# A change to a kernel

A Trainium2 kernel in raw Bass. Each change is traced through the code before it is run; then its result is given, and at the end why.

## The inputs

From the reference program:

~~~python
D_MODEL = 2048
BATCH = 1
SEQ = 1024
DEPTH = 1
CHUNK = 64
Q_BLOCK = 128
N_MIXERS = 4
BRANCH = D_MODEL
EPS = 1e-6
NEG_INF = -1e30
DIFF_V_DIM = 256
DIFF_HEADS = BRANCH // DIFF_V_DIM
DIFF_QK_DIM = DIFF_V_DIM // 2
BAND_HEAD_DIM = 64
BAND_HEADS = BRANCH // BAND_HEAD_DIM
BAND_PAST_CHUNKS = 8
BAND_PAST = BAND_PAST_CHUNKS * CHUNK
BAND_LEN = BAND_PAST + CHUNK
REL_CLIP = 256
FOX_HEAD_DIM = 128
FOX_HEADS = BRANCH // FOX_HEAD_DIM
POOL_WINDOWS = (2, 4, 8, 16)
POOL_GROUP = BRANCH // len(POOL_WINDOWS)
kernel_name = "hybrid_interleaved_streaming_encoder"
_drawn_inputs = setup_inputs
def setup_inputs(seed: int = 0) -> dict:
    key = jax.random.key(seed)
    ks = jax.random.split(key, 24)
    f32 = jnp.float32
    def nrm(k, shape, scale):
        return jax.random.normal(k, shape, f32) * scale
    D, W = D_MODEL, BRANCH
    return {
        "x": nrm(ks[0], (BATCH, SEQ, D), 1.0),
        "c": nrm(ks[1], (BATCH, D), 1.0),
        "ada_w": nrm(ks[2], (DEPTH, D, 3 * D), 0.5 * D ** -0.5),
        "ada_b": nrm(ks[3], (DEPTH, 3 * D), 0.02),
        "norm_pre": 1.0 + nrm(ks[4], (DEPTH, D), 0.05),
        "norm_post": 1.0 + nrm(ks[5], (DEPTH, D), 0.05),
        "diff_w_in": nrm(ks[6], (D, 4 * W), D ** -0.5),
        "diff_w_out": nrm(ks[7], (W, D), W ** -0.5),
        "diff_lambda_q1": nrm(ks[8], (DIFF_QK_DIM,), 0.1),
        "diff_lambda_k1": nrm(ks[9], (DIFF_QK_DIM,), 0.1),
        "diff_lambda_q2": nrm(ks[10], (DIFF_QK_DIM,), 0.1),
        "diff_lambda_k2": nrm(ks[11], (DIFF_QK_DIM,), 0.1),
        "diff_subln": 1.0 + nrm(ks[12], (DIFF_V_DIM,), 0.05),
        "band_w_in": nrm(ks[13], (D, 4 * W), D ** -0.5),
        "band_w_out": nrm(ks[14], (W, D), W ** -0.5),
        "band_rel_bias": nrm(ks[15], (BAND_HEADS, 2 * REL_CLIP + 1), 0.5),
        "fox_w_in": nrm(ks[16], (D, 4 * W + FOX_HEADS), D ** -0.5),
        "fox_w_out": nrm(ks[17], (W, D), W ** -0.5),
        "fox_forget_bias": 2.0 + nrm(ks[18], (FOX_HEADS,), 0.5),
        "pool_w_in": nrm(ks[19], (D, 2 * W), D ** -0.5),
        "pool_w_out": nrm(ks[20], (W, D), W ** -0.5),
        "pool_group_w": nrm(ks[21], (len(POOL_WINDOWS), POOL_GROUP, POOL_GROUP), POOL_GROUP ** -0.5),
        "pool_scale": 1.0 + nrm(ks[22], (W,), 0.1),
    }
def setup_inputs(seed=0):
    import zlib
    import numpy as np
    out = dict(_drawn_inputs(seed))
    spreads = {}
    factors = {'norm_pre': 3.249,
     'norm_post': 3.669,
     'diff_lambda_q1': 6.293,
     'diff_lambda_k1': 8.0,
     'diff_lambda_q2': 6.444,
     'diff_lambda_k2': 5.28,
     'diff_subln': 4.149}
    for name, (base, spread) in spreads.items():
        noise = np.random.default_rng([zlib.crc32(name.encode()), seed]).standard_normal(out[name].shape)
        drawn = base * np.exp(spread * noise) if base else spread * noise
        out[name] = __import__('jax').numpy.asarray(drawn.astype(out[name].dtype))
    for name, factor in factors.items():
        out[name] = (out[name] * factor).astype(out[name].dtype)
    return out
~~~

## The kernel

This version passes the check below. Parts that the changes do not touch are left out, as marked.

~~~python
from contextlib import ExitStack
import concourse.bass as bass
from concourse import mybir
F32 = mybir.dt.float32
F32R = mybir.dt.float32r
ALU = mybir.AluOpType
ACT = mybir.ActivationFunctionType
AX = mybir.AxisListType
P = 128
EPS = 1e-6
LAMBDA_INIT = 0.8 - 0.6
MASKED = -1e30
CHUNK = 64
def build(nc, x, c, ada_w, ada_b, norm_pre, norm_post, w_in, w_out, lq1, lk1, lq2, lk2, subln, out):
    _, SEQ, D = x.shape
    VD = subln.shape[0]
    HEADS = D // VD
    KT = D // P
    TT = SEQ // P
    HALF = SEQ // 2
    HT = HALF // P
    QKSCALE = float(lq1.shape[0]) ** -0.5
    TG = D // P
    AC = 512
# ... lines 25 to 28 left out
    KP = KT // 2
    KB = KP // 2
    PARTS_IN = 4
    GP = PARTS_IN * HEADS
    NP = 7
    NA = GP * NP
    NALL = 2 * NA
# ... lines 36 to 38 left out
    P1, P2, P6, P5, P7, P3, P4 = range(NP)
    C11, C12, C22, C21 = range(4)
    BLOCK = {P2: C11, P7: C22, P3: C12, P4: C21}
    ORDER = (C11, C22, C12, C21)
    AT = {P2: 0, P7: 1, P3: 2, P4: 3}
# ... lines 44 to 52 left out
    assert PREP0 + 4 * PREP < NA - 14
    GC = HALF
    GROUPS = D // GC
    OUTS = 2 * GROUPS * KT
    REG = OUTS - KT
    END = [(G + 1) * KT - 1 for G in range(2 * GROUPS)]
    STREAM = list(range(REG - KT)) + [u for k in range(KT) for u in (REG - KT + k, REG + k)]
    POS = {u: n for n, u in enumerate(STREAM)}
    SLOTS = [(1, 1, 1), (1, 1, 1), (1, 1, 1), (1, 1, 1), (1, 1, 2), (2, 2, 2), (2, 2, 2), (2, 2, 2)]
    assert sum(map(sum, SLOTS[:HT])) + SLOTS[HT][0] < KT - 2
# ... lines 63 to 69 stand in the diff
    assert END[EARLY] >= sum(map(sum, SLOTS)) > END[EARLY - 1]
    ctx = ExitStack()
    with ctx:
        def sem(name):
            return ctx.enter_context(nc.semaphore(name))
# ... lines 75 to 84 left out
        ident = at("ident", [P, P], F32)
        mhalf = at("mhalf", [P, TT], F32)
        ones = at("ones", [P, P], F32)
        rows = at("rows", [P, P], F32)
        cols = at("cols", [P, P], F32)
        inv_vd = at("inv_vd", [P, 1], F32)
        eps_c = at("eps_c", [P, 1], F32)
        craw = at("craw", [P, TG], F32)
        cexp = at("cexp", [P, TG], F32)
        cact = at("cact", [P, TG], F32)
        mod = at("mod", [P, 3 * KT], F32)
# ... lines 96 to 107 left out
        blk = [at(f"blk{i}", [P, 2, KB, HALF], F32R) for i in range(4)]
        x1_at = [base[0]]
        e0 = at("e0", [P, 2, KB, HALF], F32R)
        e1 = at("e1", [P, 2, KB, HALF], F32R)
# ... lines 112 to 116 left out
        raw = at("raw", [P, 2, KP, 2 * P], F32)
# ... lines 118 to 122 left out
        sums = at("sums", [P, 4, KB, P], F32)
# ... lines 124 to 126 left out
        mod_row = at("mod_row", [P, AC], F32, [cc_at[0]])
# ... lines 128 to 135 left out
        acc0 = at("acc0", [P, AC], F32, [z5_at[0] - (KB * HALF * 4) // KB])
        slotA = blk
        slotB = [e0, e1] + blk[:5]
# ... lines 139 to 143 left out
        h32 = at("h32", [P, 2, SEQ], F32, h32_at)
# ... lines 145 to 186 left out
        ps = ctx.enter_context(nc.psum_tensor("ps", [P, 8, HALF], F32))
        Y, OB, SC, VX = 2, 3, 4, 7
# ... lines 189 to 191 left out
        h_dr = dram("h_dr", [NP, P, 2, KB, HALF])
# ... lines 193 to 203 left out
        ada_used, row_ok, mod_row_ok = sem("ada_used"), sem("row_ok"), sem("mod_row_ok")
        mod_turned = sem("mod_turned")
        consts = sem("consts")
        cols_t, cols_ok = sem("cols_t"), sem("cols_ok")
        lam_p, lam_mm, lam_e, lam_ok = sem("lam_p"), sem("lam_mm"), sem("lam_e"), sem("lam_ok")
        c_e, c_ok = sem("c_e"), sem("c_ok")
        x_sq, x_ss, x_ms, x_rs, x_sc = sem("x_sq"), sem("x_ss"), sem("x_ms"), sem("x_rs"), sem("x_sc")
        acc_ok, acc_sum, mod_mm, mod_ok = sem("acc_ok"), sem("acc_sum"), sem("mod_mm"), sem("mod_ok")
        mod_sum_ok = sem("mod_sum_ok")
        xT_mm, h_ev, h_sum, h_hi = sem("xT_mm"), sem("h_ev"), sem("h_sum"), sem("h_hi")
        h_lo_p, h_lo_d = sem("h_lo_p"), sem("h_lo_d")
        stg_st = [sem("stg_st0"), sem("stg_st1")]
        blk_in = [sem(f"blk_in{i}") for i in range(NP)]
        gp_ok, gp_mm, gp_cp, gp_st = sem("gp_ok"), sem("gp_mm"), sem("gp_cp"), sem("gp_st")
        raw_in = [sem("raw_in0"), sem("raw_in1")]
        s_ok, w_hi_ok, w_ok = sem("s_ok"), sem("w_hi_ok"), sem("w_ok")
        prod, ev_a, ev_d = sem("prod"), sem("ev_a"), sem("ev_d")
# ... lines 221 to 244 left out
        R_B, R_PRE, R_POST, R_SUB, R_LAM = 0, 3 * KT, 4 * KT, 5 * KT, 5 * KT + 2
# ... lines 246 to 278 left out
        def ada_start(s):
            return ada[:, s % ADA_RING] if s % ADA_RING < 4 else ada_more[:, s % ADA_RING - 4]
# ... lines 281 to 305 left out
        def _(sp):
            def load_ada_start(s):
# ... lines 308 to 310 left out
                src = ada_v[:, 2 * r:2 * r + 2]
                for m in range(2):
                    sp.dma_start(ada_start(s)[:, :, m * 256:(m + 1) * 256],
                                 src[:, :, m * D + ch * 256:m * D + (ch + 1) * 256]).then_inc(ada0_in[s % ADA_RING], 16)
            def load_ada(s):
# ... lines 316 to 321 left out
                src = ada_v[:, 2 * r:2 * r + 2]
                if ch < 8:
                    for m in range(2):
                        sp.dma_start(ada[:, buf, :, m * 256:(m + 1) * 256],
                                     src[:, :, m * D + ch * 256:m * D + (ch + 1) * 256]).then_inc(ada_in[buf], 16)
                else:
                    g = 2 * D + (ch - 8) * AC
                    sp.dma_start(ada[:, buf], src[:, :, g:g + AC]).then_inc(ada_in[buf], 32)
            def load_raw(i):
                if i >= 2:
                    sp.wait_ge(w_ok, NP * (i - 2) + P4 + 1)
                k0, n0 = (i // GP) * KP, group_of(i) * 2 * P
                sp.dma_start(raw[:, i % 2], w_in_v[:, k0:k0 + KP, n0:n0 + 2 * P]).then_inc(raw_in[i % 2], 16)
# ... lines 335 to 339 left out
            def load_partial(i, b):
# ... lines 341 to 345 left out
                src = group_of(i), b
                sp.wait_ge(d_st[buffer_of(*src)], 16 * uses[src])
                sp.dma_start(cc[:, buf], d_dr[src[0], b]).then_inc(d_ld[buf], 16)
            def store(i, pi):
                h, part = head_part(i)
                b, o = BLOCK[pi], AT[pi]
                m, half = (0, 0, 1, 1)[b], (0, 1, 1, 0)[b]
# ... lines 353 to 358 left out
                for s, src in enumerate((ev[:, o], cc_low[:, buf])):
                    if part == 2:
                        dst = v_dr[h * SEQ + half * HALF:h * SEQ + (half + 1) * HALF].rearrange("(t p) s d -> p t s d", p=P)
                        sp.dma_start(dst[:, :, s, m * P:(m + 1) * P],
                                     src.rearrange("p (t d) -> p t d", t=HT).bitcast(F32)).then_inc(stored[o], 16)
                    else:
                        sp.dma_start((q_dr, k_dr)[part][h * 4 + m * 2 + s, :, tok], src.bitcast(F32)).then_inc(stored[o], 16)
            def load_qk(h, qb):
# ... lines 367 to 372 left out
                else:
                    sp.wait_ge(prod, NA)
# ... lines 375 to 397 left out
                a = h * NB + qb
                sp.wait_ge(oz_ok, a + 1)
                for s in range(2):
                    sp.dma_start(oz_dr[s, h * 2:h * 2 + 2, :, qb * P:(qb + 1) * P].rearrange("m p n -> p m n"),
                                 oz[:, s].bitcast(F32)).then_inc(oz_st, 16)
# ... lines 403 to 415 stand in the diff
            def load_x2(t):
                if t == 0:
                    sp.wait_ge(xT_mm, 16)
                sp.dma_start(x2[:, :, t, :], x_v[:, t, KP:KT]).then_inc(x2_in, 16)
            def store_blk(z):
                j, y = divmod(z, NP)
# ... lines 422 to 427 stand in the diff
                    load_raw(i + 2)
                if n >= 2 and (n - 2) % NP in BLOCK:
                    store_partial((n - 2) // NP, (n - 2) % NP)
                if n % 2 == 0 and n // 2 < 64:
                    load_ada(32 + n // 2)
                if n % 4 == 3 and n // 4 < TT:
                    load_x2(n // 4)
                if n == ADA0 + 16 * MODS + 8:
                    sp.wait_ge(gp_cp, 1)
                    sp.dma_start(gp_dr[:, :], gpT[0:KT, :]).then_inc(gp_st, 16)
# ... lines 438 to 443 stand in the diff
                i, pi = divmod(n, NP)
                if n < NA + 2:
                    store_partial((n - 2) // NP, (n - 2) % NP)
                if n == NA + 1:
                    load_partial(GP, C22)
                if n == NA + 2:
                    load_partial(GP, C21)
                if n == NA + 3:
                    load_partial(GP + 1, C11)
                if pi == P3 and i + 2 < 2 * GP:
                    load_raw(i + 2)
                for w in (n - 3, n - 2):
                    if w >= NA and w % NP in BLOCK and w == n - 1 - lag(w):
                        store(*divmod(w, NP))
                for w in (n - 5, n - 4):
                    if w >= NA and w % NP in BLOCK and w == n - 3 - lag(w):
# ... lines 460 to 464 left out
            def load_wo(n):
                if n < OUTS:
# ... lines 467 to 469 left out
                    else:
                        sp.wait_ge(w_ok, NALL - 1)
# ... lines 472 to 474 left out
            def load_oz(half, s, j):
                tok = slice(half * HALF, (half + 1) * HALF)
                kts = slice(j * UK, min((j + 1) * UK, KT - 2))
                sp.dma_start((hT_hi, hT_lo)[s][:, kts, tok].bitcast(F32),
                             oz_dr[s, kts, :, tok].rearrange("k p n -> p k n")).then_inc(oz_ld[half * UNITS + j], 16)
            def load_oz_first(j, s):
                if (j, s) == (UNITS - 1, 1):
                    sp.wait_ge(w_ok, NALL)
                else:
                    at_product = {(0, 1): 0, (1, 1): 1, (0, 0): 2, (1, 0): 3, (2, 0): 4, (3, 0): 5, (2, 1): 6}[j, s]
                    sp.wait_ge(prod, NALL - NP + at_product + 1)
# ... lines 486 to 515 left out
            for qb in range(NB):
                load_v(LH, qb)
                for i in range(3):
# ... lines 519 to 523 left out
                    if i == 0:
# ... lines 525 to 532 left out
                        if qb == 3:
                            sp.wait_ge(prod, NALL)
# ... lines 535 to 586 left out
        def _(pool):
            TTP = nc.gpsimd.tensor_tensor
            nc.gpsimd.memset(ones[:, :], 1.0).then_inc(consts, 1)
            nc.gpsimd.memset(ident[:, :], 0.0).then_inc(consts, 1)
            pool.wait_ge(consts, 2)
            nc.gpsimd.affine_select(out=ident[:, :], in_=ident[:, :], compare_op=ALU.not_equal, fill=1.0,
                                    base=0, pattern=[[-1, P]], channel_multiplier=1).then_inc(consts, 1)
            nc.gpsimd.memset(mhalf[:, :], -0.5).then_inc(consts, 1)
# ... lines 595 to 600 stand in the diff
                TTP(rsx[:, col], ssx[:, 0, col], ssx[:, 1, col], ALU.add).then_inc(x_ss, 1)
                pool.wait_ge(x_ss, t + 1)
# ... lines 603 to 621 stand in the diff
                src = (h32[:, 0, 0:HALF], h32[:, 1, 0:HALF], h32[:, 1, HALF:SEQ],
                       tB[:, 0], tB[:, 1], tB[:, 2], tB[:, 3])[y]
                TTP(stg[:, z % 2, 1], src, stg[:, z % 2, 0].bitcast(F32), ALU.subtract).then_inc(h_lo_p, 1)
            for n in range(NA):
                i, pi = divmod(n, NP)
                if P6 <= pi <= P3:
                    add_w(i + 1, pi - P6)
                w, g = divmod(n - ADA0 - 16, 16)
                if g == 0 and 0 <= w < MODS:
                    pool.wait_ge(acc_ok, 16 * (w + 1))
                    TTP(acc[:, w % 2, 0], acc[:, w % 2, 0], acc[:, w % 2, 1], ALU.add).then_inc(acc_sum, 1)
# ... lines 633 to 635 left out
            def slot(n):
                i, pi = divmod(n, NP)
                if n - 1 >= NA and (n - 1) % NP in BLOCK:
                    f, fp = divmod(n - 1, NP)
                    h, part = head_part(f)
                    if part == 1:
# ... lines 642 to 644 left out
                        TTP(cc_low[:, buf], cc[:, buf], ev[:, o].bitcast(F32), ALU.subtract).then_inc(post_p, 1)
                if P6 <= pi <= P3 and i + 1 < 2 * GP:
                    add_w(i + 1, pi - P6)
            def out_factor(a):
                pool.wait_ge(sq_done, a + 1)
                TTP(oms[:, :], oss[:, :], inv_vd[:, :], ALU.mult).then_inc(pl_mean, 1)
                pool.wait_ge(pl_mean, a + 1)
                TTP(oms[:, :], oms[:, :], eps_c[:, :], ALU.add).then_inc(pl_ms, 1)
                pool.wait_ge(pl_ms, a + 1)
                TTP(orr[:, :], oms[:, :], mhalf[:, 0:1], ALU.pow).then_inc(pl_rs, 1)
# ... lines 655 to 657 left out
                TTP(ofac[:, :], orr[:, :], rinv[:, 0:1], ALU.mult).then_inc(fac_ok, 1)
            for n in range(NA, NA + PARTS_IN * NP):
                slot(n)
            n = NA + PARTS_IN * NP
# ... lines 662 to 670 left out
            for n, tiles in enumerate([slice(0, HT)] + [slice(t, t + 1) for t in range(HT)]):
                pool.wait_ge(yms_ok, n + 1)
                nc.gpsimd.tensor_scalar(yrs[:, tiles], yms[:, tiles], 1.0 / D, EPS, ALU.mult, ALU.add).then_inc(yr1, 1)
                pool.wait_ge(yr1, n + 1)
                TTP(yrs[:, tiles], yrs[:, tiles], mhalf[:, tiles], ALU.pow).then_inc(yrs_ok, 1)
        @block.scalar
        def _(act):
            A = nc.scalar.activation
            act.dma_start(craw[:, :], c[0].rearrange("(p t) -> p t", t=TG)).then_inc(c_in, 16)
            for lo, hi, v in ((R_B, R_PRE, ada_b[0]), (R_PRE, R_POST, norm_pre[0]), (R_POST, R_SUB, norm_post[0]),
# ... lines 681 to 683 left out
            def high_w(m):
                i, pi = divmod(m, NP)
                a, slot_ = raw[:, i % 2], m % RING
                if pi == P1:
                    act.wait_ge(raw_in[i % 2], 16 * (i // 2 + 1))
                if pi in (P5, P6, P7, P3):
                    act.wait_ge(s_ok, 4 * i + (P5, P6, P7, P3).index(pi) + 1)
                src = {P1: a[:, 0::2, 0:P], P2: a[:, 1::2, 0:P], P6: sums[:, 1], P5: sums[:, 0], P7: sums[:, 2],
                       P3: sums[:, 3], P4: a[:, 1::2, P:2 * P]}[pi]
                if m >= RING:
                    act.wait_ge(prod, m - RING + 1)
                A(ring[:, slot_, 0], src, ACT.Copy).then_inc(w_hi_ok, 1)
            act.wait_ge(c_in, 16)
            A(cexp[:, :], craw[:, :], ACT.Exp, scale=-1.0).then_inc(c_e, 1)
            for t in range(TT):
                if t == 1:
                    act.wait_ge(lam_mm, 1)
                    A(lam[:, 0:2], ps[:, OB, P:P + 2], ACT.Exp).then_inc(lam_e, 1)
                act.wait_ge(x_in[t], 32)
                if t:
                    act.wait_ge(x_sq, 2 * t)
                A(junk[:, :].rearrange("p (k c) -> p k c", c=P), x1[:, :, t, :], ACT.Square,
# ... lines 706 to 711 stand in the diff
                k, half = 2 * js + q // 2, q % 2
                if q == 0:
                    act.wait_ge(mod_ok, js + 1)
                    if js:
                        act.wait_ge(h_lo_d, NP * min(js, 4))
                        act.wait_ge(h_sum, 4 * js)
                    if js > 4:
                        act.wait_ge(h_lo_p, NP * (js - 4))
# ... lines 720 to 726 stand in the diff
                b = {P1: C11, P6: C12, P5: C22, P4: C21}[pi]
                buf = buffer_of(i, b)
                act.wait_ge(prod, n + 1)
                if uses[i, b] > 1:
# ... lines 731 to 741 stand in the diff
                    else:
                        act.wait_ge(h_sum, 4 * j + y - 2)
                    src = (h32[:, 0, 0:HALF], h32[:, 1, 0:HALF], h32[:, 1, HALF:SEQ],
                           tA[:, 0], tA[:, 1], tA[:, 2], tA[:, 3])[y]
                    A(slotA[(P1, P2, P3, P5, P7, P6, P4)[y]][:, 0, j], src, ACT.Copy).then_inc(h_hi, 1)
# ... lines 747 to 756 left out
            def high_blk(z):
                j, y = divmod(z, NP)
                if y == 0:
                    act.wait_ge(h_ev, 4 * (4 + j) + 4)
                if y >= 3:
                    act.wait_ge(h_sum, 4 * (4 + j) + y - 2)
                if z >= 2:
                    act.wait_ge(stg_st[z % 2], 16 * (z // 2))
# ... lines 765 to 778 stand in the diff
                if n:
                    high_w(n + LOOK)
                j, r = divmod(n - PREP0, PREP)
                if 0 <= j < 4 and r < 4:
# ... lines 783 to 792 stand in the diff
                b, o = BLOCK[pi], AT[pi]
                if i > GP:
                    act.wait_ge(stored[o], 32 * (i - GP))
                src = cc[:, buffer_of(i, b)]
                if part == 2:
                    act.wait_ge(vt_mm, 4 * h + o + 1)
                    A(ev[:, o], ps[:, VX], ACT.Copy).then_inc(post_hi, 1)
                else:
                    act.wait_ge(*read_out(i, pi))
                    if part == 3:
                        A(evf[:, o], src, ACT.Tanh, scale=0.5).then_inc(post_hi, 1)
                    else:
                        A(ev[:, o], src, ACT.Copy, scale=QKSCALE if part == 0 else 1.0).then_inc(post_hi, 1)
            def slot_w(n):
                if n == NA:
                    first_out(NA - 1)
                if n + LOOK < NALL:
                    high_w(n + LOOK)
            def posts(n):
                for w in (n - 2, n - 1):
                    if w >= NA and w % NP in BLOCK and w == n - lag(w):
                        post_high(w)
            def exps(h, qb, m):
# ... lines 816 to 819 left out
                A(prob[:, m, 0:n], ps[:, bank:bank + 2].rearrange("p b n -> p (b n)")[:, 0:n], ACT.Exp,
                  bias=nmax[:, m:m + 1], accum_out=lsum[:, m:m + 1]).then_inc(exp_done, 1)
            def oz_high(h, qb):
# ... lines 823 to 830 left out
                A(dst, ozf[:, :, :], ACT.Copy).then_inc(oz_hi_ok, 1)
            def aT_high(h, qb):
                for half, (b, e) in enumerate(halves(qb)):
                    act.wait_ge(t_done, turned(h * NB + qb, half))
                    A(aT_hi[:, b:e], ps[:, SC + half].rearrange("p (n c) -> p n c", c=P)[:, 0:e - b],
                      ACT.Copy).then_inc(at_hi_ok, 1)
            def square(h, qb):
# ... lines 838 to 842 left out
                A(osq[:, :], ps[:, OB, 0:VD], ACT.Square, scale=rinv[:, 0:1], accum_out=oss[:, :]).then_inc(sq_done, 1)
            def before(a):
                return divmod(a - 1, NB)
            def split_next(u):
                n = u + 1
                if n < REG:
                    act.wait_ge(wo_in[POS[n] % 4], (POS[n] // 4 + 1) * 16)
                    if n < 2:
                        act.wait_ge(prod, NALL - 1)
                    else:
                        act.wait_ge(wo_used, n - 1)
                    A(w_hi[:, n % 2], w_raw[:, POS[n] % 4], ACT.Copy).then_inc(wo_hi_ok, 1)
                if REG - KT <= n < REG:
# ... lines 856 to 859 left out
                    A(wl_hi[:, m - REG].rearrange("p (a c) -> p a c", c=P), w_raw[:, POS[m] % 4],
                      ACT.Copy).then_inc(wo_hi_ok, 1)
# ... lines 862 to 886 left out
            def y_square(G, t):
# ... lines 888 to 892 left out
                A(ysq[:, :], ps[:, OUT_BANK[t]], ACT.Square, accum_out=yss[:, t, G % GROUPS:G % GROUPS + 1]).then_inc(yss_ok, 1)
# ... lines 894 to 933 left out
        def _(dve):
            V = nc.vector
            TTV, STT = V.tensor_tensor, V.scalar_tensor_tensor
            dve.wait_ge(c_e, 1)
            V.tensor_scalar(cexp[:, :], cexp[:, :], 1.0, None, ALU.add).then_inc(c_ok, 1)
# ... lines 939 to 941 left out
            TTV(cact[:, :], craw[:, :], cexp[:, :], ALU.mult).then_inc(c_ok, 1)
            dve.wait_ge(cols_t, 1)
            V.tensor_copy(cols[:, 0:R_LAM + 4], ps[:, OB, 0:R_LAM + 4]).then_inc(cols_ok, 1)
            dve.wait_ge(cols_ok, 1)
            TTV(lamp[:, 0:1], cols[:, R_LAM:R_LAM + 1], cols[:, R_LAM + 1:R_LAM + 2], ALU.mult).then_inc(lam_p, 1)
            TTV(lamp[:, 1:2], cols[:, R_LAM + 2:R_LAM + 3], cols[:, R_LAM + 3:R_LAM + 4], ALU.mult).then_inc(lam_p, 1)
            V.tensor_scalar(sub8[:, :], cols[:, R_SUB:R_SUB + 2], (1.0 - LAMBDA_INIT) / 2, None, ALU.mult).then_inc(cols_ok, 1)
            dve.wait_ge(lam_e, 1)
            TTV(lam[:, 2:3], lam[:, 1:2], lam[:, 0:1], ALU.subtract).then_inc(lam_ok, 1)
            dve.wait_ge(lam_ok, 1)
            V.tensor_scalar(lam[:, 3:4], lam[:, 2:3], -LAMBDA_INIT, None, ALU.add).then_inc(lam_ok, 1)
            def low_w(m):
                i, pi = divmod(m, NP)
                a, slot_ = raw[:, i % 2], m % RING
                src = {P1: a[:, 0::2, 0:P], P2: a[:, 1::2, 0:P], P6: sums[:, 1], P5: sums[:, 0], P7: sums[:, 2],
                       P3: sums[:, 3], P4: a[:, 1::2, P:2 * P]}[pi]
                dve.wait_ge(w_hi_ok, m + 1)
                TTV(ring[:, slot_, 1], src, ring[:, slot_, 0].bitcast(F32), ALU.subtract).then_inc(w_ok, 1)
            def block_sums(js, t, which):
                if js > 4 and which == 0:
                    dve.wait_ge(h_lo_p, NP * (js - 4))
                if which == 0:
                    dve.wait_ge(h_ev, 4 * js + 2)
                    i = TTV(t[:, 0], h32[:, 0, 0:HALF], h32[:, 0, HALF:SEQ], ALU.subtract)
                elif which == 1:
                    dve.wait_ge(h_ev, 4 * js + 4)
                    i = TTV(t[:, 1], h32[:, 1, HALF:SEQ], h32[:, 0, HALF:SEQ], ALU.subtract)
                elif which == 2:
                    dve.wait_ge(h_sum, 4 * js + 1)
                    i = STT(t[:, 2], t[:, 0], -1.0, h32[:, 1, HALF:SEQ], ALU.mult, ALU.subtract)
                else:
                    dve.wait_ge(h_sum, 4 * js + 3)
                    i = STT(t[:, 3], t[:, 2], -1.0, h32[:, 1, 0:HALF], ALU.mult, ALU.subtract)
                i.then_inc(h_sum, 1)
# ... lines 976 to 981 stand in the diff
                    g, src = 2 * (s % 8) + m, ada_start(s)[:, m]
                    if g == 2 * ON_DVE[0]:
                        i = V.tensor_scalar(acc0[:, :], src, cact[:, g:g + 1], None, ALU.mult)
                    else:
                        dve.wait_ge(row_ok, taken(s)[1] - 2 + m)
                        i = STT(acc0[:, :], src, cact[:, g:g + 1], acc0[:, :], ALU.mult, ALU.add)
# ... lines 988 to 1000 stand in the diff
                    cols[:, R_PRE + k:R_PRE + k + 2], ALU.mult).then_inc(mod_ok, 1)
                def low_h(y):
                    dve.wait_ge(h_hi, NP * ch + y + 1)
                    src = (h32[:, 0, 0:HALF], h32[:, 1, 0:HALF], h32[:, 1, HALF:SEQ],
                           tA[:, 0], tA[:, 1], tA[:, 2], tA[:, 3])[y]
                    dst = slotA[(P1, P2, P3, P5, P7, P6, P4)[y]]
                    TTV(dst[:, 1, ch], src, dst[:, 0, ch].bitcast(F32), ALU.subtract).then_inc(h_lo_d, 1)
                low_h(0)
# ... lines 1009 to 1027 stand in the diff
                bank, buf = ps[:, bank_of(i, pi)], cc[:, buffer_of(i, b)]
                dve.wait_ge(prod, n + 1)
                dve.wait_ge(ev_a, 4 * i + {P2: 1, P3: 2, P7: 3}[pi])
                if pi == P7:
                    STT(buf, bank, -1.0, buf, ALU.mult, ALU.subtract).then_inc(ev_d, 1)
                else:
                    TTV(buf, bank, buf, ALU.add).then_inc(ev_d, 1)
            def ada_row(w):
                ch, g = divmod(w, 16)
                s = 32 + w // 2
                if w == 0:
                    dve.wait_ge(h_lo_d, 4 * NP)
# ... lines 1040 to 1043 left out
                dst, src = acc[:, ch % 2, g % 2], ada[:, s % 4, w % 2]
                if g < 2:
                    i = V.tensor_scalar(dst, src, cact[:, g:g + 1], None, ALU.mult)
                else:
                    dve.wait_ge(acc_ok, w - 1)
                    i = STT(dst, src, cact[:, g:g + 1], dst, ALU.mult, ALU.add)
                i.then_inc(acc_ok, 1)
            def mod_cols(w):
                dve.wait_ge(mod_mm, w + 1)
                if w < 4:
                    k = 2 * (4 + w)
                    TTV(mod[:, k:k + 2], ps[:, OB, 0:2], cols[:, R_B + k:R_B + k + 2], ALU.add).then_inc(mod_sum_ok, 1)
                    STT(mod[:, KT + k:KT + k + 2], ps[:, OB, 2:4], 1.0,
                        cols[:, R_B + KT + k:R_B + KT + k + 2], ALU.add, ALU.add).then_inc(mod_sum_ok, 1)
                    dve.wait_ge(mod_sum_ok, 2 * (4 + w) + 2)
                    TTV(mod[:, KT + k:KT + k + 2], mod[:, KT + k:KT + k + 2],
                        cols[:, R_PRE + k:R_PRE + k + 2], ALU.mult).then_inc(mod_ok, 1)
                else:
                    k = 2 * KT + 4 * (w - 4)
                    TTV(mod[:, k:k + 4], ps[:, OB, 0:4], cols[:, R_B + k:R_B + k + 4], ALU.add).then_inc(mod_ok, 1)
                    if w == MODS - 1:
                        dve.wait_ge(mod_ok, 4 + MODS)
                        TTV(mod[:, 2 * KT:3 * KT], mod[:, 2 * KT:3 * KT], cols[:, R_POST:R_POST + KT],
                            ALU.mult).then_inc(gp_ok, 1)
            for n in range(NA):
                if n and (n - 1) % NP in (P2, P7, P3):
# ... lines 1070 to 1088 left out
            def take(n):
# ... lines 1090 to 1092 left out
                dve.wait_ge(prod, n + 1)
                if pi in (P1, P6, P5, P4):
                    dve.wait_ge(d_ld[buffer_of(i, b)], 16 * loads[i, b])
                else:
                    dve.wait_ge(ev_d, 3 * GP + NP * (i - GP) + {P2: P1, P7: P5, P3: P6}[pi] + 1)
# ... lines 1098 to 1153 left out
            def oz_low(h, qb):
# ... lines 1155 to 1160 left out
                else:
                    TTV(oz[:, 1], ozf[:, :, :], oz[:, 0].bitcast(F32), ALU.subtract).then_inc(oz_ok, 1)
            def combine(h, qb):
# ... lines 1164 to 1168 left out
                STT(coef[:, :], lsum[:, 0:1], lam[:, 3:4], rinv[:, 1:2], ALU.mult, ALU.mult).then_inc(coef_ok, 1)
                dve.wait_ge(coef_ok, a + 1)
                STT(prob[:, 0, 0:n], prob[:, 1, 0:n], coef[:, 0:1], prob[:, 0, 0:n],
                    ALU.mult, ALU.add).then_inc(comb_done, 1)
            def aT_low(h, qb):
                for half, (b, e) in enumerate(halves(qb)):
                    dve.wait_ge(at_hi_ok, turned(h * NB + qb, half))
# ... lines 1176 to 1211 left out
            def y_scale(G, t):
                half, g = G // GROUPS, G % GROUPS
# ... lines 1214 to 1225 left out
            def y_rms(G, tiles):
                dve.wait_ge(yss_ok, G * HT + tiles.stop)
                V.tensor_reduce(out=yms[:, tiles], in_=yss[:, tiles, :], axis=AX.X, op=ALU.add).then_inc(yms_ok, 1)
            def finish(half, t):
                dve.wait_ge(yrs_ok, 1 + half * (t + 1))
                dve.wait_ge(y_ok, (half + 1) * GROUPS * HT - (HT - 1 - t if half else 0))
                if t == 0:
                    dve.wait_ge(xh_in, (half + 1) * HT * 16)
                if half:
                    tok = slice(t * P, (t + 1) * P)
                    for e in range(PARTS):
                        kts = slice(e * KT // PARTS, (e + 1) * KT // PARTS)
                        y, r = yx[:, kts, tok], x_late[:, kts, tok]
                        STT(r, y, yrs[:, t:t + 1], r, ALU.mult, ALU.add).then_inc(fin, 1)
                else:
                    y, r = y_sb[:, t], x_sb[:, t]
                    STT(r, y, yrs[:, t:t + 1], r, ALU.mult, ALU.add).then_inc(fin, 1)
# ... lines 1243 to 1301 left out
            for v in range(u + 2, REG):
                split_next(v)
                if v < u + 2 + HT:
                    t, n = v - u - 2, EARLY * GC // P
                    dve.wait_ge(y_ok, EARLY * HT)
                    V.tensor_copy(y_sb[:, t, 0:n * P].rearrange("p (k c) -> p k c", c=P),
                                  yx[:, 0:n, HALF + t * P:HALF + (t + 1) * P]).then_inc(y_moved, 1)
# ... lines 1309 to 1314 left out
        def _(pe):
            MM, TR = nc.tensor.matmul, nc.tensor.transpose
            pe.wait_ge(consts, 6)
            pe.wait_ge(rows_in, 8 * 16)
            TR(ps[:, OB, 0:R_LAM + 4], rows[0:R_LAM + 4, :], ident[0:R_LAM + 4, 0:R_LAM + 4]).then_inc(cols_t, 1)
            pe.wait_ge(lam_p, 2)
            MM(ps[:, OB, P:P + 2], ones[:, :], lamp[:, :], start=True, stop=True).then_inc(lam_mm, 1)
            def x_turn(y):
                js, q = divmod(y, 4)
                k, half = 2 * (js % 4) + q // 2, q % 2
# ... lines 1325 to 1360 stand in the diff
                MM(dst, a_hi, b_lo, start=False, stop=False, skip_group_check=True)
                return MM(dst, a_lo, b_hi, start=False, stop=stop, skip_group_check=True)
            def begin(j):
                for pi in EARLY_PRODUCTS:
                    if j == 0:
                        pe.wait_ge(w_ok, pi + 1)
                    pe.wait_ge(h_lo_d, NP * j + start_low(pi))
                    three(ps[:, bank_of(0, pi)], ring[:, pi, 0, j], ring[:, pi, 1, j],
# ... lines 1369 to 1385 stand in the diff
                if pi == P1 and i >= 2:
                    pe.wait_ge(*read_out(i - 2, P4))
                elif pi == P2 and i:
                    pe.wait_ge(*read_out(i - 1, P3))
                elif pi == P6:
                    pe.wait_ge(*read_out(i, P1))
                elif pi == P5:
                    pe.wait_ge(*read_out(i, P2))
                elif pi == P7:
                    pe.wait_ge(*read_out(i, P6))
                elif pi == P3:
                    pe.wait_ge(*read_out(i, P5))
                elif pi == P4:
                    pe.wait_ge(*read_out(i, P7))
                if n == NP:
                    pe.wait_ge(*read_out(0, P3))
                if i == GP:
                    pe.wait_ge(blk_in[pi], 16)
                at_ = (slotA if i < GP else slotB)[pi]
                first = pi in (P1, P2, P5)
                for j in range(KB - 1 if n in EARLY_PRODUCTS else 0, KB):
                    if i == 0:
                        pe.wait_ge(h_lo_d, NP * j + start_low(pi))
                    last = three(ps[:, bank_of(i, pi)], ring[:, n % RING, 0, j], ring[:, n % RING, 1, j],
                                 at_[:, 0, j], at_[:, 1, j], first and j == 0, j == KB - 1)
                last.then_inc(prod, 1)
            for n in range(NA):
                w, g = divmod(n - ADA0 - 16 - 2, 16)
                if g == 0 and 0 <= w < MODS:
                    pe.wait_ge(acc_sum, w + 1)
                    pe.wait_ge(mod_ok, 4 + w)
                    for b in range(4):
                        i = MM(ps[:, OB, b:b + 1], acc[:, w % 2, 0, b * P:(b + 1) * P], ones[:, 0:1], start=True, stop=True)
                    i.then_inc(mod_mm, 1)
                if n == ADA0 + 16 * MODS + 5:
                    pe.wait_ge(gp_ok, 1)
                    TR(ps[0:KT, OB, 0:P], mod[:, 2 * KT:3 * KT], ident[:, :]).then_inc(gp_mm, 1)
                j, r = divmod(n - PREP0, PREP)
                if 0 <= j < 4 and r < 4:
                    x_turn(16 + 4 * j + r)
                product(n)
            def slot(n):
                if n - 2 >= NA and (n - 2) % NP in BLOCK:
# ... lines 1429 to 1505 left out
            def tick(u):
                G, k = divmod(u, KT)
                half = G // GROUPS
                if G % GROUPS == 0 and k % UK == 0:
                    pe.wait_ge(oz_ld[half * UNITS + k // UK], 2 * 16)
                if G % GROUPS == 0 and k == KT - 2:
                    pe.wait_ge(oz7_ok, (half + 1) * HT)
# ... lines 1513 to 1571 left out
~~~

## The check

Each version is built for the chip and then run in the instruction-level simulator with its race detector on. The run must end, and the outputs must be finite and agree with the reference within bounds. A version can fail by a data race, a semaphore race, a deadlock, NaN or inf, wrong values, a read of memory that it has not written, or a refusal by the build. The simulator fills memory that was never written with NaN and refuses most reads of bytes that still belong to an earlier tile.

## Change 1, to the kernel above

~~~diff
--- before.py
+++ after.py
@@ -63,7 +63,8 @@
     PARTS = 4
     EARLY = 2
     OUT_BANK = (0, 1, 2, 7)
-    X_BANK = (3, 5, 6, 7)
+    X_BANK = (5, 6, 7)
+    ROW_BANK = (4, 3)
     EARLY_PRODUCTS = (0, 1, 3)
     ON_DVE = (1, 3, 5)
     ADA_RING = 6
@@ -403,13 +404,13 @@
             def before(a):
                 return divmod(a - 1, NB)
             for t in range(TT):
+                if t == HT:
+                    load_raw(0)
                 sp.dma_start(x1[:, :, t, :], x_v[:, t, 0:KP]).then_inc(x_in[t], 16)
                 sp.dma_start(x2s[:, t], x[0, t * P:(t + 1) * P, D // 2:D]).then_inc(x_in[t], 16)
                 load_ada_start(t)
             for s in range(8, 4 * 8):
                 load_ada_start(s)
-                if s == 11:
-                    load_raw(0)
             sp.wait_ge(*taken(28))
             sp.wait_ge(*taken(29))
             load_raw(1)
@@ -422,6 +423,14 @@
                 sp.wait_ge(h_lo_p, z + 1)
                 op = (P1, P2, P3, P5, P7, P6, P4)[y]
                 sp.dma_start(h_dr[op, :, :, j], stg[:, z % 2].bitcast(F32)).then_inc(stg_st[z % 2], 16)
+            def load_blk(op):
+                if op < 2:
+                    for e in range(2):
+                        sp.wait_ge(stg_st[e], 16 * 14)
+                    sp.wait_ge(xT_mm, 32)
+                else:
+                    sp.wait_ge(prod, NA - NP + op - 1)
+                sp.dma_start(slotB[op][:, :, :, :].bitcast(F32), h_dr[op]).then_inc(blk_in[op], 16)
             for n in range(NA):
                 i, pi = divmod(n, NP)
                 if pi == P3:
@@ -438,6 +447,10 @@
                 j, r = divmod(n - PREP0 - 5, PREP)
                 if 0 <= j < 4 and r < NP:
                     store_blk(j * NP + r)
+                if n in (NA - 22, NA - 20):
+                    load_blk((n - NA + 22) // 2)
+                if n > NA - 6:
+                    load_blk(n - NA + 7)
                 if NA - 3 <= n < NA - 1:
                     load_partial(GP, (C11, C12)[n - NA + 3])
             def slot(n):
@@ -595,6 +608,19 @@
             nc.gpsimd.memset(inv_vd[:, :], 1.0 / VD).then_inc(consts, 1)
             nc.gpsimd.memset(eps_c[:, :], EPS).then_inc(consts, 1)
             pool.wait_ge(consts, 6)
+            def add_w(i, which):
+                if which == 0:
+                    pool.wait_ge(raw_in[i % 2], 16 * (i // 2 + 1))
+                a11, a12 = raw[:, i % 2, 0::2, 0:P], raw[:, i % 2, 1::2, 0:P]
+                a21, a22 = raw[:, i % 2, 0::2, P:2 * P], raw[:, i % 2, 1::2, P:2 * P]
+                if i:
+                    pool.wait_ge(w_ok, NP * (i - 1) + (P5, P6, P7, P3)[which] + 1)
+                if i == 1 and which == 0:
+                    pool.wait_ge(h_lo_d, 3 * NP + 5)
+                if which in (1, 3):
+                    pool.wait_ge(s_ok, 4 * i + (which + 1) // 2)
+                one, two = ((a21, a22), (sums[:, 0], a11), (a11, a21), (sums[:, 1], a12))[which]
+                TTP(sums[:, which], one, two, ALU.add).then_inc(s_ok, 1)
             for t in range(TT):
                 col = slice(t, t + 1)
                 pool.wait_ge(x_sq, 2 * t + 2)
@@ -603,19 +629,8 @@
                 nc.gpsimd.tensor_scalar(rsx[:, col], rsx[:, col], 1.0 / D, EPS, ALU.mult, ALU.add).then_inc(x_ms, 1)
                 pool.wait_ge(x_ms, t + 1)
                 TTP(rsx[:, col], rsx[:, col], mhalf[:, col], ALU.pow).then_inc(x_rs, 1)
-            def add_w(i, which):
-                if which == 0:
-                    pool.wait_ge(raw_in[i % 2], 16 * (i // 2 + 1))
-                a11, a12 = raw[:, i % 2, 0::2, 0:P], raw[:, i % 2, 1::2, 0:P]
-                a21, a22 = raw[:, i % 2, 0::2, P:2 * P], raw[:, i % 2, 1::2, P:2 * P]
-                if i:
-                    pool.wait_ge(w_ok, NP * (i - 1) + (P5, P6, P7, P3)[which] + 1)
-                if which in (1, 3):
-                    pool.wait_ge(s_ok, 4 * i + (which + 1) // 2)
-                one, two = ((a21, a22), (sums[:, 0], a11), (a11, a21), (sums[:, 1], a12))[which]
-                TTP(sums[:, which], one, two, ALU.add).then_inc(s_ok, 1)
-            for which in range(4):
-                add_w(0, which)
+                if t >= HT:
+                    add_w(0, t - HT)
             def low_blk(z):
                 j, y = divmod(z, NP)
                 pool.wait_ge(h_hi, 4 * NP + z + 1)
@@ -706,6 +721,9 @@
                   accum_out=ssx[:, 0, t:t + 1]).then_inc(x_sq, 1)
                 act.wait_ge(x_sq, 2 * t + 1)
                 A(junk[:, :], x2s[:, t], ACT.Square, accum_out=ssx[:, 1, t:t + 1]).then_inc(x_sq, 1)
+                if t in (5, 6):
+                    for m in (2 * t - 10, 2 * t - 9):
+                        high_w(m)
             act.wait_ge(x_sq, 2 * TT)
             def modulate(y):
                 js, q = divmod(y, 4)
@@ -720,7 +738,7 @@
                 if js == 4 and q == 0:
                     act.wait_ge(mod_mm, MODS)
                 act.wait_ge(xT_mm, y + 1)
-                A(h32[:, q // 2, half * HALF:(half + 1) * HALF], ps[:, X_BANK[q] if js < 4 else VX], ACT.Identity,
+                A(h32[:, q // 2, half * HALF:(half + 1) * HALF], ps[:, X_BANK[y % 3] if js < 4 else VX], ACT.Identity,
                   scale=mod[:, KT + k:KT + k + 1], bias=mod[:, k:k + 1]).then_inc(h_ev, 1)
             def first_out(n):
                 i, pi = divmod(n, NP)
@@ -731,11 +749,8 @@
                     act.wait_ge(d_st[buf], 16 * (uses[i, b] - 1))
                 A(cc[:, buf], ps[:, bank_of(i, pi)], ACT.Copy, scale=-1.0 if pi == P4 else 1.0).then_inc(ev_a, 1)
             for j in range(4):
-                if j in (1, 2):
-                    for m in (2 * j - 2, 2 * j - 1):
-                        high_w(m)
                 act.wait_ge(*taken(8 * j + 7))
-                A(mod_row[0:1, :], ps[0:1, SC], ACT.Copy).then_inc(mod_row_ok, 1)
+                A(mod_row[0:1, :], ps[0:1, ROW_BANK[j % 2]], ACT.Copy).then_inc(mod_row_ok, 1)
                 def high_h(y):
                     if y < 3:
                         act.wait_ge(h_ev, 4 * j + (1, 3, 4)[y])
@@ -765,14 +780,6 @@
                 src = (h32[:, 0, 0:HALF], h32[:, 1, 0:HALF], h32[:, 1, HALF:SEQ],
                        tB[:, 0], tB[:, 1], tB[:, 2], tB[:, 3])[y]
                 A(stg[:, z % 2, 0], src, ACT.Copy).then_inc(h_hi, 1)
-            def load_blk(op):
-                if op < 2:
-                    for e in range(2):
-                        act.wait_ge(stg_st[e], 16 * 14)
-                    act.wait_ge(xT_mm, 32)
-                else:
-                    act.wait_ge(prod, NA - NP + op - 1)
-                act.dma_start(slotB[op][:, :, :, :].bitcast(F32), h_dr[op]).then_inc(blk_in[op], 16)
             for n in range(NA):
                 if n > 1 and (n - 1) % NP in (P1, P6, P5, P4):
                     first_out(n - 1)
@@ -783,10 +790,6 @@
                     modulate(16 + 4 * j + r)
                 if 0 <= j < 4 and 4 <= r < 4 + NP:
                     high_blk(j * NP + r - 4)
-                if n in (NA - 22, NA - 20):
-                    load_blk((n - NA + 22) // 2)
-                if n > NA - 6:
-                    load_blk(n - NA + 7)
             def post_high(n):
                 i, pi = divmod(n, NP)
                 h, part = head_part(i)
@@ -976,6 +979,9 @@
             for t in range(TT):
                 dve.wait_ge(x_rs, t + 1)
                 V.tensor_scalar(x1[:, :, t, :], x1[:, :, t, :], rsx[:, t:t + 1], None, ALU.mult).then_inc(x_sc, 1)
+                if t in (5, 6):
+                    for m in (2 * t - 10, 2 * t - 9):
+                        low_w(m)
             def rows0(s):
                 dve.wait_ge(ada0_in[s % ADA_RING], 32 * (s // ADA_RING + 1))
                 for m in range(2):
@@ -988,13 +994,10 @@
                     i.then_inc(row_ok, 1)
             dve.wait_ge(x_sq, 2 * TT)
             for ch in range(4):
-                if ch in (1, 2):
-                    for m in (2 * ch - 2, 2 * ch - 1):
-                        low_w(m)
                 dve.wait_ge(mod_turned, ch + 1)
                 k = 2 * ch
-                TTV(mod[:, k:k + 2], ps[:, SC, 0:2], cols[:, R_B + k:R_B + k + 2], ALU.add).then_inc(mod_sum_ok, 1)
-                STT(mod[:, KT + k:KT + k + 2], ps[:, SC, 2:4], 1.0,
+                TTV(mod[:, k:k + 2], ps[:, ROW_BANK[ch % 2], 0:2], cols[:, R_B + k:R_B + k + 2], ALU.add).then_inc(mod_sum_ok, 1)
+                STT(mod[:, KT + k:KT + k + 2], ps[:, ROW_BANK[ch % 2], 2:4], 1.0,
                     cols[:, R_B + KT + k:R_B + KT + k + 2], ALU.add, ALU.add).then_inc(mod_sum_ok, 1)
                 dve.wait_ge(mod_sum_ok, 2 * ch + 2)
                 TTV(mod[:, KT + k:KT + k + 2], mod[:, KT + k:KT + k + 2],
@@ -1009,19 +1012,19 @@
                 block_sums(ch, tA, 0)
                 low_h(1)
                 block_sums(ch, tA, 1)
+                low_h(3)
                 if ch < 3:
                     rows0(8 * ch + 8 + ON_DVE[0])
-                low_h(3)
                 block_sums(ch, tA, 2)
                 low_h(2)
+                if ch < 3:
+                    rows0(8 * ch + 8 + ON_DVE[1])
                 low_h(4)
                 block_sums(ch, tA, 3)
                 if ch < 3:
-                    rows0(8 * ch + 8 + ON_DVE[1])
+                    rows0(8 * ch + 8 + ON_DVE[2])
                 low_h(5)
                 low_h(6)
-                if ch < 3:
-                    rows0(8 * ch + 8 + ON_DVE[2])
             def first_out(n):
                 i, pi = divmod(n, NP)
                 b = BLOCK[pi]
@@ -1325,36 +1328,36 @@
                 if js < 4:
                     if y == 0:
                         pe.wait_ge(x_sc, TT)
-                    if y == 0:
-                        pe.wait_ge(cols_ok, 1)
-                        pe.wait_ge(lam_e, 1)
-                    if js:
-                        pe.wait_ge(h_ev, y - 3)
+                    if y >= 3:
+                        pe.wait_ge(h_ev, y - 2)
                 else:
                     if y == 16:
                         pe.wait_ge(x_sc, 2 * TT)
                     pe.wait_ge(h_ev, y)
                 src = x1 if js < 4 else x2
                 for t in range(HT):
-                    i = TR(ps[:, X_BANK[q] if js < 4 else VX, t * P:(t + 1) * P], src[:, k, half * HT + t], ident[:, :])
+                    i = TR(ps[:, X_BANK[y % 3] if js < 4 else VX, t * P:(t + 1) * P], src[:, k, half * HT + t], ident[:, :])
                 i.then_inc(xT_mm, 1)
             def ada_rows(s):
                 ch, r = divmod(s, 8)
                 if s == 0:
                     pe.wait_ge(c_ok, 3)
                 pe.wait_ge(ada0_in[s % ADA_RING], 32 * (s // ADA_RING + 1))
-                if r == 0 and ch:
-                    pe.wait_ge(mod_ok, ch)
+                if s == 8:
+                    pe.wait_ge(cols_ok, 1)
+                    pe.wait_ge(lam_e, 1)
+                if r == 0 and ch >= 2:
+                    pe.wait_ge(mod_ok, ch - 1)
                 for g in (2 * r, 2 * r + 1):
-                    i = MM(ps[0:1, SC], cact[:, g:g + 1], ada_start(s)[:, g % 2], start=g == 0, stop=g == TG - 1)
+                    i = MM(ps[0:1, ROW_BANK[ch % 2]], cact[:, g:g + 1], ada_start(s)[:, g % 2], start=g == 0, stop=g == TG - 1)
                 i.then_inc(ada_used, 1)
             def ada_sum(ch):
                 pe.wait_ge(row_ok, 2 * len(ON_DVE) * ch)
-                MM(ps[0:1, SC], ones[:, 0:1], acc0[:, :], start=False, stop=False)
+                MM(ps[0:1, ROW_BANK[ch % 2]], ones[:, 0:1], acc0[:, :], start=False, stop=False)
             def mod_turn(ch):
                 pe.wait_ge(mod_row_ok, ch + 1)
                 for b in range(4):
-                    i = MM(ps[:, SC, b:b + 1], mod_row[0:1, b * P:(b + 1) * P], ones[0:1, 0:1], start=True, stop=True)
+                    i = MM(ps[:, ROW_BANK[ch % 2], b:b + 1], mod_row[0:1, b * P:(b + 1) * P], ones[0:1, 0:1], start=True, stop=True)
                 i.then_inc(mod_turned, 1)
             def three(dst, a_hi, a_lo, b_hi, b_lo, start, stop):
                 MM(dst, a_hi, b_hi, start=start, stop=False, skip_group_check=True)
@@ -1369,17 +1372,18 @@
                           slotA[pi][:, 0, j], slotA[pi][:, 1, j], j == 0, False)
             for ch in range(4):
                 for r in range(8):
+                    if r == 6 and ch:
+                        begin(ch - 1)
                     if r == 7 and ch:
                         ada_sum(ch)
                     if not on_dve(8 * ch + r):
                         ada_rows(8 * ch + r)
-                    if r == (4 if ch else 7):
-                        for q in range(4):
-                            x_turn(4 * ch + q)
+                    if r == 1 and ch:
+                        x_turn(4 * ch - 1)
+                for q in range(3):
+                    x_turn(4 * ch + q)
                 mod_turn(ch)
-                if ch >= 2:
-                    begin(ch - 2)
-            begin(2)
+            x_turn(15)
             def product(n):
                 i, pi = divmod(n, NP)
                 pe.wait_ge(w_ok, n + 1)
~~~

### Trace

1. Hunks in order.
   - Constants: `X_BANK` becomes (5, 6, 7) and `ROW_BANK = (4, 3)` is new. Bank 3 is also `OB`.
   - SP prefix: `load_raw(0)` moves from s == 11 to before x tile 4 (`raw[:, 0]`, `raw_in[0]`).
   - SP main loop: `load_blk` arrives after `store_blk`, at n = NA-22, NA-20 and NA-5..NA-1 (`slotB`, `blk_in`, waits on `stg_st`, `xT_mm`, `prod`).
   - Pool: `add_w` is defined earlier, `add_w(0, t - HT)` runs inside the x loop, and i == 1 gains a wait on `h_lo_d`.
   - ACT: `high_w(0..3)` moves to t = 5, 6. `modulate` reads `X_BANK[y % 3]`, the row copy reads `ROW_BANK[j % 2]`, and the `load_blk` calls leave.
   - DVE: `low_w(0..3)` moves to t = 5, 6, mod columns read `ROW_BANK`, and `rows0` is reordered among the `low_h` calls.
   - PE: x bank rotation, row bank rotation, waits moved to s == 8, `mod_ok` waits relaxed, `begin(ch - 1)` at r == 6, `x_turn` spread out.

2. Sizes: D=2048, so KT=16, KP=8, KB=4, TT=8, HT=4, HEADS=8, GP=32, NA=224. HALF=512 fp32 is one bank of 2 KiB.

3. X bank rotation. `x_turn(y)` writes X_BANK[y % 3] and for y >= 3 waits `h_ev >= y - 2`. The previous user of that bank is y-3, whose evacuation makes h_ev = y-2. y=3 needs 1, y=8 needs 6, y=15 needs 13: all exact. y=16 moves to VX=7 and waits `h_ev >= 16`. `modulate(y)` waits `xT_mm >= y+1`. No two engines meet in one bank here.

4. Is every transpose still issued once? ch 0 issues 0,1,2. ch 1 issues 3 at r == 1, then 4,5,6. ch 2 issues 7, then 8,9,10. ch 3 issues 11, then 12,13,14, and `x_turn(15)` follows. The r == 1 call stands outside the `on_dve` test, so ON_DVE containing 1 does not drop it.

5. Bank 3 as row bank. Its initial users are the transpose of `rows` and the lambda matmul, read by DVE (`cols_ok` 1) and ACT (`lam_e` 1). The first row write there is ch = 1, s = 8, r = 0, which is on PE and now waits both. ch 0 rows go to bank 4 and x uses 5-7, so dropping the two waits from y == 0 exposes nothing.

6. Relaxed reuse. ch=2 writes bank 4 after `mod_ok >= 1`, that is after DVE took ch 0's columns. ch=3 writes bank 3 after `mod_ok >= 2`. `mod_turn(ch)` overwrites its bank after `mod_row_ok >= ch+1`. The later `MM(ps[:, OB, b:b + 1]...)` waits `mod_ok >= 4 + w`, so ch 3's reads are finished. The first row matmul has start at g == 0 and each group has its own bank, so no foreign start clears a partial row. `begin` uses `bank_of`, whose body is left out; the old code ran it beside row bank 4 and x banks 3,5,6,7, and the printed start and wait pattern fits three other banks.

7. `mod_row` and `acc0` overwrite. ACT copies row j after `taken(8*j + 7)`; PE issues those rows after `mod_turn(j-1)`, and the Trainium skill states that matmuls complete in program order. `rows0(8*ch + 9)` restarts `acc0` after `mod_turned >= ch+1`, which follows `ada_sum(ch)` on PE. Both are closed.

8. Deadlock in the prefix? In ch=1 PE: row 8, `x_turn(3)` needing h_ev 1 (`mod_ok` 1, from DVE after `mod_turn(0)`), rows 10, 12, then `begin(0)` needing low blocks of ch 0. DVE's ch 0 trip has `rows0(9)`, `rows0(11)`, `rows0(13)`; load 13 needs ring slot 13 % 6 = 1, freed by row 7 before `mod_turn(0)`. `ada_sum(1)` needs `row_ok` 6, from the same trip. PE then issues x_turn(4..6), needing h_ev 2, 3, 4, all from ACT's trip 0. In the middle trip ch=2, load 21 needs row 15, also before `mod_turn(1)`. In ch=3 x_turn(14) needs h_ev 12, from ACT's trip 2. No cycle. The `low_h` order is still 0,1,3,2,4,5,6, so the `start_low` counts hold.

9. Early weights. SP issues raw(0) with no wait before x tile 4. Pool makes s_ok 1 at t=4, 2 at t=5, 3 at t=6, 4 at t=7. ACT `high_w(2)` (P6) at t=6 needs s_ok 2; `high_w(3)` (P5) needs s_ok 1. Pool at t=5 needs x_sq 12, issued before ACT's t=5 weights. DVE at t=5 waits x_rs 6 and then w_hi_ok 1, 2; ACT does not wait on DVE there. It runs. Later `high_w(n + LOOK)` calls are unaltered.

10. Do those early writes hit live bytes? Old `sums` and `ring` writes followed all x squares; new ones run while `x2s[:, 6]`, `x2s[:, 7]` and `junk` live. Addresses of `ring`, `x2s` and `junk` are in left-out lines. `sums` and `raw` are printed without an explicit address argument. The old raw(0) had no printed wait on the squares either. `load_raw(1)` still waits 28 and 29. No printed line shows an overlap; this remains a risk.

11. Pool's new wait: `h_lo_d >= 3*7+5 = 26` at `add_w(1, 0)`. DVE reaches 26 of 28 in its ch 3 trip without needing `add_w(1, 0)`. Closed.

12. `load_blk` on SP. At n=202 it waits 14 stores on each staging semaphore. SP itself issues those stores, so store 27, at n = PREP0 + 3*PREP + 11, must come no later than n=202: PREP0 + 3*PREP <= 191. The old ACT order needed `high_blk(27)`, at PREP0 + 3*PREP + 10, no later than 202: <= 192. Only equality at 192 would hang. PREP0 and PREP are left out; the assertion `PREP0 + 4 * PREP < NA - 14` does not exclude it. Inside one n, `store_blk` stands before `load_blk`, which suits 191.

13. Late `load_blk`: n=219 waits prod 218, n=223 waits prod 222. Product 221 needs raw 31 and earlier read-outs; the raw(32) load was issued at n=215. `load_raw(33)` at n=222 waits w_ok 224, which needs weights of index up to 223 only. Stores through n-2 precede each wait. op=2 overwrites `blk[0]` after product 217 (P1), its last reader; op=6 follows product 221. Closed.

14. Weighing: all PSUM rotations and the printed waits close. The riskiest new access is the row matmul into bank 3 at s == 8, closed by `pe.wait_ge(cols_ok, 1)` and `pe.wait_ge(lam_e, 1)`. What stays open are the unseen addresses of step 10 and the one-value hang of step 12. The forecast is a pass.

Verdict before the run: it passes the check (chance of passing: 80 in 100).

### Result

The version passed the check. It also gave the right result on a Trainium2 chip.

## Why change 1 passed

A near version deadlocked:

~~~text
DeadlockException: Deadlock detected!
simulate(): machine quiescent with 18 timeline(s) still parked — deadlock:
  core 0 I-12548: parked on SemWait { wait: SyncWait { sync_type: semaphore, id: 167, ant_name: Some("w_ok"), wait_mode: sem_ge_imm, wait_value: Some(4), wait_reg: None }, receive_overhead_ns: 12 }
  core 0 I-205: parked on SemWait { wait: SyncWait { sync_type: semaphore, id: 121, ant_name: Some("ada_used"), wait_mode: sem_ge_imm, wait_value: Some(12), wait_reg: None }, receive_overhead_ns: 0 }
[cut]
~~~

From that version to this one:

~~~diff
--- before.py
+++ after.py
@@ -722,4 +722,7 @@
                 act.wait_ge(x_sq, 2 * t + 1)
                 A(junk[:, :], x2s[:, t], ACT.Square, accum_out=ssx[:, 1, t:t + 1]).then_inc(x_sq, 1)
+                if t in (5, 6):
+                    for m in (2 * t - 10, 2 * t - 9):
+                        high_w(m)
             act.wait_ge(x_sq, 2 * TT)
             def modulate(y):
@@ -747,7 +750,4 @@
                 A(cc[:, buf], ps[:, bank_of(i, pi)], ACT.Copy, scale=-1.0 if pi == P4 else 1.0).then_inc(ev_a, 1)
             for j in range(4):
-                if j in (1, 2):
-                    for m in (2 * j - 2, 2 * j - 1):
-                        high_w(m)
                 act.wait_ge(*taken(8 * j + 7))
                 A(mod_row[0:1, :], ps[0:1, ROW_BANK[j % 2]], ACT.Copy).then_inc(mod_row_ok, 1)
@@ -980,4 +980,7 @@
                 dve.wait_ge(x_rs, t + 1)
                 V.tensor_scalar(x1[:, :, t, :], x1[:, :, t, :], rsx[:, t:t + 1], None, ALU.mult).then_inc(x_sc, 1)
+                if t in (5, 6):
+                    for m in (2 * t - 10, 2 * t - 9):
+                        low_w(m)
             def rows0(s):
                 dve.wait_ge(ada0_in[s % ADA_RING], 32 * (s // ADA_RING + 1))
@@ -992,7 +995,4 @@
             dve.wait_ge(x_sq, 2 * TT)
             for ch in range(4):
-                if ch in (1, 2):
-                    for m in (2 * ch - 2, 2 * ch - 1):
-                        low_w(m)
                 dve.wait_ge(mod_turned, ch + 1)
                 k = 2 * ch
~~~

The fragile place is the earlier `begin(ch - 1)` at `r == 6`. In chunk 1 it calls `begin(0)`, which waits `w_ok` for `pi + 1` over `EARLY_PRODUCTS = (0, 1, 3)`, so up to 4. PE reaches `mod_turn(1)` only afterwards.

In the near version DVE ran `low_w(2)` and `low_w(3)` at the top of its `ch == 2` trip, behind the `ch == 1` wait `dve.wait_ge(mod_turned, ch + 1)`, which needs 2. PE therefore waited for DVE's third trip while DVE's second trip waited for PE. I-12548, parked on `w_ok` 4, is likely that PE wait. The parked `ada_used` 12 fits row 14: eight rows of chunk 0 plus rows 8, 10 and 12 make 11, and row 14 follows `begin(0)`. That waiter is likely a ring load; the body of `taken` is not printed.

In the passing version `high_w` and `low_w` for 0 to 3 run at `t in (5, 6)`, before either engine enters its chunk loop. Pool supplies `s_ok` 1 at t=4 and 2 at t=5 through `add_w(0, t - HT)`, so `w_ok` reaches 4 without any `mod_turned`. The deciding rule, from the code and matched by the message: a queue blocked at a wait cannot issue the later increment its peer needs.

The trace in hindsight. The forecast was right. Step 9 decided it: `low_w(0)` to `low_w(3)` complete in the x loop, with the `s_ok` values recounted correctly. Step 8 walked the right PE queue but listed `begin(0)` as needing only low blocks of chunk 0; it left out the `w_ok` wait of up to 4, so the trace never joined the early weights to the cycle they prevent. Step 6 rested on the unprinted `bank_of`, step 10 on unprinted addresses, step 12 on unprinted `PREP0` and `PREP`. The pass settles the hang of step 12 and, for the simulated run, the overlap of step 10.

To carry over. When a consumer's wait moves earlier in one engine's chunk loop, find the trip in which the other engine makes the last awaited increment, and check that no wait ahead of it depends on work the first engine issues after its own wait.
